# A change to a kernel

A Trainium2 kernel in raw Bass. Each change is traced through the code before it is run; then its result is given, and at the end why.

## The inputs

From the reference program:

~~~python
D_MODEL = 1024
BATCH = 1
SEQ = 256
DEPTH = 2
GRID_W = 64
CTX_LEN = 256
RET_HEADS = 4
RET_DK = 128
RET_DV = 256
RET_CHUNK = 128
RET_GAMMA_EXP0 = 5
NA_HEADS = 8
NA_DH = 64
NA_KH_MAX = 8
NA_KW = 16
FOU_GROUPS = 4
FOU_DG = 128
N_BRANCH = 3
D_FF = 2816
ROPE_BASE = 10000.0
LN_EPS = 1e-6
RET_QK_W = RET_HEADS * RET_DK
RET_V_W = RET_HEADS * RET_DV
NA_W = NA_HEADS * NA_DH
FOU_W = FOU_GROUPS * FOU_DG
SPLIT_SIZES = (RET_QK_W, RET_QK_W, RET_V_W, RET_V_W, NA_W, NA_W, NA_W, FOU_W, N_BRANCH * D_MODEL)
SPLIT_POINTS = tuple(sum(SPLIT_SIZES[:i + 1]) for i in range(len(SPLIT_SIZES) - 1))
D_IN = sum(SPLIT_SIZES)
DEEPNORM_ALPHA = (2 * DEPTH) ** 0.25
DEEPNORM_BETA = (8 * DEPTH) ** -0.25
kernel_name = 'hybrid_retention_natten_fnet_prefix_trunk'
~~~

The reference program's inputs, by name, type and shape:

~~~text
x: float32 [1, 256, 1024]
c: float32 [1, 1024]
ctx: float32 [1, 256, 1024]
c_ctx: float32 [1024]
ada_w: float32 [2, 1024, 9216]
ada_b: float32 [2, 9216]
ln_w: float32 [2, 3, 1024]
ln_b: float32 [2, 3, 1024]
ffa_w1: float32 [2, 1024, 2816]
ffa_w3: float32 [2, 1024, 2816]
ffa_w2: float32 [2, 2816, 1024]
mix_w_in: float32 [2, 1024, 8192]
ret_decay_logit: float32 [2, 2, 4]
ret_gn_w: float32 [2, 1024]
ret_gn_b: float32 [2, 1024]
ret_w_out: float32 [2, 1024, 1024]
na_rpb: float32 [2, 8, 15, 31]
na_w_out: float32 [2, 512, 1024]
fou_w_out: float32 [2, 512, 1024]
mix_w_o: float32 [2, 1024, 1024]
ffb_w1: float32 [2, 1024, 2816]
ffb_w3: float32 [2, 1024, 2816]
ffb_w2: float32 [2, 2816, 1024]
~~~

## The kernel

This version passes the check below. Parts that the changes do not touch are left out, as marked.

~~~python
import itertools
from contextlib import ExitStack
import concourse.bass as bass
from concourse import mybir
F32 = mybir.dt.float32
F32R = mybir.dt.float32r
ALU = mybir.AluOpType
ACT = mybir.ActivationFunctionType
AXX = mybir.AxisListType.X
P = 128
D = 1024
KD = D // P
SEQ = CTX = 256
TOK = SEQ + CTX
NT = TOK // P
LT = SEQ // P
DEPTH = 2
FF = 2816
KF = FF // P
GRID_W = 64
ROWS = SEQ // GRID_W
RH, DK, DV = 4, 128, 256
NH, DH = 8, 64
FG = 4
RPB_R, RPB_C = 15, 31
TAB = 128
EPS = 1e-6
ALPHA = float((2 * DEPTH) ** 0.25)
C_RQ, C_RK, C_RV, C_RG = 0, 512, 1024, 2048
C_NQ, C_NK, C_NV, C_FU, C_GT = 3072, 3584, 4096, 4608, 5120
RING = 4
TAIL = RING
UN = 1024
# ... lines 34 to 41 stand in the diff
        return [(p, 0, SEQ) for p in range(KF)]
# ... lines 43 to 52 stand in the diff
        nonlocal u
        at[name] = u
        u += n
    put("first", N_FIRST)
    for l in range(DEPTH):
        two = 2 if l < DEPTH - 1 else 1
        put(("w13", 3 * l), 2 * len(ffn_steps(3 * l)))
        put(("w2", 3 * l), 2 * KF)
        put(("ret_in", l), len(ret_steps(l)))
        put(("rv", l), 8)
        put(("fu", l), 4)
        put(("na_in", l), 2 * 4)
        put(("nv", l), 4)
# ... lines 66 to 71 left out
def trunk(nc, io, out):
    AT = plan()
    END = AT["end"]
    ctx = ExitStack()
    with ctx:
        def sem(name):
            return ctx.enter_context(nc.semaphore(name))
        def sb(name, shape, dt=F32, scope=ctx):
            return scope.enter_context(nc.sbuf_tensor(name, shape, dt))
        ps = ctx.enter_context(nc.psum_tensor("ps", [P, 8, 512], F32))
# ... lines 82 to 85 left out
        swap = sb("swap", [P, P])
        ropeC = sb("ropeC", [P, SEQ])
        ropeS = sb("ropeS", [P, SEQ])
# ... lines 89 to 120 left out
        with Scope() as s:
            rv = sb("rv", [P, NT, RH * DV], scope=s)
# ... lines 123 to 126 left out
        with Scope() as s:
            nkq = sb("nkq", [P, 2, 4, TOK], scope=s)
            nv = sb("nv", [P, NT, NH * DH], scope=s)
# ... lines 130 to 137 left out
        with Scope() as mix:
            rgz = sb("rgz", [P, KD, TOK], scope=mix)
            with Scope() as s:
                kq = sb("kq", [P, 8, TOK], scope=s)
# ... lines 142 to 145 left out
                rq2 = sb("rq2", [P, 2, SEQ], scope=s)
# ... lines 147 to 163 left out
        tab = nc.dram_tensor("rpb_table", [DEPTH, NH, RPB_R, TAB], F32).ap()
        loaded = [sem(f"loaded{i}") for i in range(RING)]
        w_rounded, w_split, unit_done = sem("w_rounded"), sem("w_split"), sem("unit_done")
# ... lines 167 to 171 left out
        ada_step, adab_turned, adab_copied, adab_ready = [sem(n) for n in ("ada_step", "adab_turned", "adab_copied", "adab_ready")]
        gbias_in, first_mm, ada_mm, gate_ready, mods_ready = [sem(n) for n in ("gbias_in", "first_mm", "ada_mm", "gate_ready", "mods_ready")]
        y_tile, ln_in, post_stat, post_rstd, x_ready = [sem(n) for n in ("y_tile", "ln_in", "post_stat", "post_rstd", "x_ready")]
# ... lines 175 to 178 left out
        in_copied, rv_copied, nv_copied = sem("in_copied"), sem("rv_copied"), sem("nv_copied")
        rg_sig, rg_silu = sem("rg_sig"), sem("rg_silu")
        rope_mm, rope_done = sem("rope_mm"), sem("rope_done")
        dec_arg, dec_exp, dec_ready = sem("dec_arg"), sem("dec_exp"), sem("dec_ready")
        rv_tile, nv_tile, r_score, r_prob, r_out, r_sq, r_var, r_vare, r_rstd, r_diag, r_spread, r_taken, r_used, r_fin = [
            sem(n) for n in ("rv_tile", "nv_tile", "r_score", "r_prob", "r_out", "r_sq", "r_var", "r_vare", "r_rstd", "r_diag", "r_spread", "r_taken", "r_used", "r_fin")]
# ... lines 185 to 190 left out
        g_sig, g_sum = sem("g_sig"), sem("g_sum")
        dve_step, pool_step = sem("dve_step"), sem("pool_step")
        stored = sem("stored")
        def tiles(i):
            return NT if i < SUBS - 2 else LT
        def htiles(i):
            return NT if i < SUBS - 1 else LT
        def post0(i):
            return sum(tiles(j) for j in range(i))
        def pre0(i):
            return sum(htiles(j) for j in range(i))
# ... lines 202 to 208 stand in the diff
        def in_banks(i):
            return [h_bank(i, t) + j for t in range(LT) for j in range(2)]
        def free_bank(i, n):
            return OUT_BANKS[i][n]
        def mid(l):
            return TOK if l < DEPTH - 1 else SEQ
        ffns = [i for i in range(SUBS) if i % 3 != 1]
        def ff0(i):
            return sum(len(ffn_steps(j)) for j in ffns if j < i)
        def half_step(i, p, half):
            if i == SUBS - 1 or p >= HEAD:
                return p
            return p if half == 0 else KF + p
        def stage0(i):
# ... lines 223 to 233 stand in the diff
        f_items = [[(gr, s) for gr in range(FG) for s in range(2 if l < DEPTH - 1 else 1)] for l in range(DEPTH)]
        r0 = [0, len(r_items[0])]
        n0 = [0, len(n_items[0])]
# ... lines 237 to 239 left out
        def streams(i):
            return 2 if tiles(i) == NT else 1
        def early(l):
            return 2 // (len(r_items[l]) // RH)
        def key_n(item):
            return TOK if item[1] == 0 else CTX
        def chunks(i):
            if i < 0:
                return [(0, 0)]
            return [(i, 2)] + ([(i + 1, 0), (i + 1, 1)] if i + 1 < SUBS else [])
# ... lines 250 to 260 left out
        def load_bias(queue, l, h):
            for r in range(ROWS):
                row = (l * NH + h) * RPB_R + 7 - r
                src = bass.AP(tab.tensor, offset=row * TAB, ap=[[1, GRID_W], [TAB, ROWS], [1, GRID_W]])
# ... lines 265 to 269 left out
        def _(sp):
            def unit(u, src):
                if u >= N_FIRST + RING:
                    sp.wait_ge(w_split, u - RING + 1)
                elif u >= RING:
                    sp.wait_ge(unit_done, u - RING + 1)
                s = u % RING
                k = src.shape[1]
                sp.dma_start(raw[:, s, :].rearrange("p (k n) -> p k n", k=k), src).then_inc(loaded[s], 16)
# ... lines 279 to 285 left out
            def gate_bias(i):
# ... lines 287 to 289 left out
                sp.dma_start(gbias[:], io["ada_b"][i // 3, c:c + D].partition_broadcast(P)).then_inc(gbias_in, 16)
# ... lines 291 to 297 left out
            def ln_params(i):
                if i % 3 == 1:
                    sp.wait_ge(unit_done, AT["wo", i // 3])
# ... lines 301 to 305 left out
            def ffn(i):
# ... lines 307 to 312 left out
                pace = FFN_ADA if i + 1 < SUBS else LAST_ADA
# ... lines 314 to 326 left out
            def mixer(l):
# ... lines 328 to 330 left out
                for n, (r, lo, hi) in enumerate(ret_steps(l)):
                    c0 = C_RG if r < KD else C_RK - KD * P if r < 12 else C_RQ - 12 * P
# ... lines 333 to 350 left out
                for h in range(2, NH):
                    sp.wait_ge(n_max, n0[l] + len(n_items[l]) // NH * (h - 1))
# ... lines 353 to 373 left out
            for t in range(LT):
                sp.wait_ge(x_ready, post0(SUBS - 1) + t + 1)
# ... lines 376 to 378 left out
        def _(act):
            A = nc.scalar
            def rounded(u):
# ... lines 382 to 385 left out
                act.wait_ge(unit_done, u - RING + 1)
                A.activation(wh[:, s, :], raw[:, s, :], ACT.Copy).then_inc(w_rounded, 1)
            def normalise(i, t):
                act.wait_ge(pre_rstd, pre0(i) + t + 1)
                if t >= LT:
                    act.wait_ge(h_lo, pre0(i) + t - LT + 1)
                A.activation(tB[:, t % 2], x[:, t], ACT.Identity, scale=mv[:, 1, t, 2:3],
                             bias=mv[:, 1, t, 3:4]).then_inc(pre_norm, 1)
            def modulate(i, t):
                act.wait_ge(mods_ready, 2 * (i + 1))
                act.wait_ge(h_turned, pre0(i) + t + 1)
                b = h_bank(i, t)
                y = ps[:, b:b + 2].rearrange("p a n -> p (a n)").rearrange("p (k n) -> p k n", k=KD)
                s = t // LT
                for k in range(KD):
                    ins = A.activation(tB[:, t % 2, k * P:(k + 1) * P], y[:, k], ACT.Identity, scale=modT[:, i % 2, 1, k, s:s + 1],
                                       bias=modT[:, i % 2, 0, k, s:s + 1])
                ins.then_inc(h_mod, 1)
                act.wait_ge(h_mod, pre0(i) + t + 1)
                A.activation(hh[:, :, t * P:(t + 1) * P], tB[:, t % 2].rearrange("p (k n) -> p k n", k=KD),
                             ACT.Copy).then_inc(h_hi, 1)
            def stage(i, u, src, n, q):
                sh_ = (stage_m if i % 3 == 1 else stage_f)[0]
                half, k0 = divmod(q, n)
                if q >= TAIL:
                    act.wait_ge(unit_done, u + q - TAIL + 1)
# ... lines 412 to 415 left out
                A.activation(sh_[:, q % TAIL], src[:, k0, half * SEQ:(half + 1) * SEQ], ACT.Copy).then_inc(stage_hi, 1)
# ... lines 417 to 429 left out
            def begin(i, u):
# ... lines 431 to 439 left out
                else:
                    for t in range(LT):
                        normalise(i, t)
                        for j in range(2):
                            rounded(u + 2 * t + j)
                modulate(i, 0)
                modulate(i, 1)
            def ffn(i):
                u, m = AT["w13", i], ff0(i)
                B, steps = in_banks(i), ffn_steps(i)
                for q, (p, lo, hi) in enumerate(steps):
                    v, j = u + 2 * q, q % 2
                    if i == 0:
                        if q == 0:
                            normalise(i, 2)
# ... lines 455 to 474 stand in the diff
                f, b = 2 * l * RH + h, (2 * l + 1) * RH + h
                act.wait_ge(dec_arg, RH * l + h + 1)
                if RH * l + h >= 1:
# ... lines 478 to 481 left out
            def retention(l):
# ... lines 483 to 486 left out
                for t in range(len(items)):
# ... lines 488 to 490 left out
                    A.activation(rq2[:], ps[:, 4 + t % 3].rearrange("p (a n) -> p a n", a=2), ACT.Square).then_inc(r_sq, 1)
# ... lines 492 to 516 left out
                        A.copy(ah[:, pr, 0:N], ps[:, 4 + pr % 2, 0:N]).then_inc(n_hi, 1)
            def mixer(l):
                i, N = 3 * l + 1, mid(l)
# ... lines 520 to 531 stand in the diff
                act.dma_start(dft_d[:], io["k_dft_d"]).then_inc(dft_in, 16)
                act.dma_start(dft_n[:], io["k_dft_n"]).then_inc(dft_in, 16)
                for p in range(4):
                    act.wait_ge(in_copied, 4 + in0[l] + max(n for n, (r, a, b) in enumerate(ret_steps(l)) if r // 2 == p) + 1)
# ... lines 536 to 541 left out
                u = AT["rv", l]
# ... lines 543 to 548 left out
                for t, (gr, s) in enumerate(f_items[l]):
                    act.wait_ge(f_two, f0[l] + t + 1)
                    A.copy(fh[:, gr, s * SEQ:(s + 1) * SEQ], ps[:, 6 + t % 2, 0:SEQ]).then_inc(f_hi, 1)
# ... lines 552 to 558 left out
                for t in range(NT):
                    act.wait_ge(*((nv_tile, (NT - 1) * l + t + 1) if t < NT - 1 else (unit_done, u + 4)))
                    A.copy(nv[:, t], ps[:, t]).then_inc(nv_copied, 1)
# ... lines 562 to 565 left out
                def gate(v, mm, w):
                    act.wait_ge(unit_done, v + 2 * w + 1)
                    act.wait_ge(g_sum, 40 * l + 5 * mm + 2 * w + 1)
                    A.activation(sg[:, w, 0:N], ps[:, (0, 2, 5)[w], 0:N], ACT.Sigmoid).then_inc(g_sig, 1)
                for mm in range(KD):
# ... lines 571 to 578 left out
                    if mm == KD - 1:
                        act.wait_ge(unit_done, v + 4)
# ... lines 581 to 584 left out
            act.sem_inc(g_sig, 3)
# ... lines 586 to 598 left out
            for dst, name in ((flip, "k_flip"), (swap, "k_swap"), (ropeC, "k_rope_c"), (ropeS, "k_rope_s"), (wmask, "k_wmask")):
                act.dma_start(dst[:], io[name]).then_inc(const_in, 16)
# ... lines 601 to 604 left out
            act.wait_ge(pad_in, 16 * DEPTH)
            for l in range(DEPTH):
                act.dma_start(tab[l].rearrange("h r c -> (h r) c"), pad[:, l, :]).then_inc(tab_in, 16)
            act.wait_ge(tab_in, 16 * DEPTH)
# ... lines 609 to 621 left out
        def _(pool):
# ... lines 623 to 628 left out
            def rstd(which, t, done):
# ... lines 630 to 637 left out
                G.tensor_scalar(m[:, 3:4], m[:, 3:4], -1.0, None, ALU.mult).then_inc(done, 1)
# ... lines 639 to 665 left out
        def _(dve):
# ... lines 667 to 701 left out
            def take_mods(s, w, bank, scale):
# ... lines 703 to 706 left out
                V.scalar_tensor_tensor(out=modT[:, s % 2, w, :, 0:ns], in0=y[:, :, 0:ns], scalar=scale, in1=b, op0=ALU.mult,
                                       op1=ALU.add).then_inc(mods_ready, 1)
            def turned_mods(i, w):
# ... lines 710 to 720 left out
                V.tensor_tensor(m, m, b, ALU.add).then_inc(mods_ready, 1)
            def next_mods(i, w, bank):
                dve.wait_ge(ada_mm, ada_sums(i + 1) - 1 + w)
                take_mods(i + 1, w, bank, float(DV))
            def stats(src, which, t, done):
                for k in range(2):
                    ins = V.bn_stats(st[:, which, t % 2, 6 * k:6 * k + 6], src[:, k * 512:(k + 1) * 512])
                link(ins)
                V.bn_aggr(mv[:, which, t, 0:2], st[:, which, t % 2, 0:12]).then_inc(done, 1)
            def residual(i, t):
# ... lines 731 to 742 stand in the diff
                link(V.scalar_tensor_tensor(out=a, in0=x[:, t], scalar=ALPHA, in1=a, op0=ALU.mult, op1=ALU.add))
                stats(a, 0, t, post_stat)
            def front(i, t):
                a = tA[:, t % 2]
                dve.wait_ge(post_rstd, post0(i - 1) + t + 1)
                link(V.scalar_tensor_tensor(out=a, in0=a, scalar=mv[:, 0, t, 0:1], in1=lnw[:], op0=ALU.subtract, op1=ALU.mult))
                V.scalar_tensor_tensor(out=x[:, t], in0=a, scalar=mv[:, 0, t, 2:3], in1=lnb[:], op0=ALU.mult,
                                       op1=ALU.add).then_inc(x_ready, 1)
                if i < SUBS and t < htiles(i):
                    dve.wait_ge(x_ready, post0(i - 1) + t + 1)
                    stats(x[:, t], 1, t, pre_stat)
            def rest(i, t):
                dve.wait_ge(h_hi, pre0(i) + t + 1)
                V.tensor_tensor(hl[:, :, t * P:(t + 1) * P], tB[:, t % 2].rearrange("p (k n) -> p k n", k=KD),
                                f(hh[:, :, t * P:(t + 1) * P]), ALU.subtract).then_inc(h_lo, 1)
            def first_norm():
                ada(-1, 0)
                dve.wait_ge(x_in, 16 * NT)
# ... lines 761 to 765 left out
                dve.wait_ge(adab_turned, DEPTH)
                V.tensor_copy(adaT[:].rearrange("p l r -> p (l r)"), ps[:, 6, 0:DEPTH * 72]).then_inc(adab_copied, 1)
                dve.wait_ge(adab_copied, 1)
                for l in range(DEPTH):
# ... lines 770 to 772 left out
                dve.wait_ge(unit_done, N_FIRST)
# ... lines 774 to 776 left out
                for j in range(RING):
                    split(N_FIRST + j)
                for t in range(LT):
# ... lines 780 to 785 stand in the diff
                        for t in range(LT):
                            rest(i, t)
                    return
                residual(i, 0)
                residual(i, 1)
                front(i, 0)
                front(i, 1)
                if i < SUBS:
                    for j in range(RING):
                        split(u + j)
                    for t in range(LT):
                        rest(i, t)
            def stage(i, src, n, q):
# ... lines 799 to 803 left out
            def down(i, u, src, n):
                for q in range(TAIL, n * (2 if both(i) else 1)):
                    split(u + q)
                    stage(i, src, n, q)
                    if both(i):
                        k0 = q - n
                        if k0 == 4:
                            residual(i + 1, 0)
                        if k0 == (6 if n == KF else 5):
                            residual(i + 1, 1)
                        if k0 == (8 if n == KF else 6):
                            front(i + 1, 0)
                        if k0 == (10 if n == KF else 7):
                            front(i + 1, 1)
                        if k0 == 16:
                            rest(i + 1, 0)
                        if k0 == 18:
                            rest(i + 1, 1)
            def ffn(i):
# ... lines 823 to 829 stand in the diff
                    if i == 0:
# ... lines 831 to 847 stand in the diff
                    V.tensor_tensor(g[:, p, lo:hi], sgb, ps[:, B[2 * j + 1], lo:hi], ALU.mult).then_inc(ff_mul, 1)
                    if q == gate_step:
                        for st in range(streams(i)):
                            b0 = free_bank(i, st)
                            take_gates(i, st, (b0, b0 + 1))
                    if i + 1 < SUBS and q in (17, 22):
                        turned_mods(i, (q - 17) // 5)
                    for _ in range(pace[q]):
                        ada(i, n)
# ... lines 857 to 866 stand in the diff
                ff_, bb = 2 * l * RH + h, (2 * l + 1) * RH + h
                d = dec[:, h % 2, 0:2]
                link(V.tensor_scalar(d, dist[:, 0], small[:, 5, ff_:ff_ + 1], None, ALU.mult))
                V.scalar_tensor_tensor(out=d, in0=dist[:, 1], scalar=small[:, 5, bb:bb + 1], in1=d, op0=ALU.mult,
# ... lines 871 to 875 left out
            def retention(l):
                items, b = r_items[l], r0[l]
                per = len(items) // RH
                def probs(t):
# ... lines 880 to 889 left out
                    V.scalar_tensor_tensor(out=rp[:, t % 2, 0:n], in0=y, scalar=float(DK ** -0.5), in1=dec[:, h % 2, 0:n],
                                           op0=ALU.mult, op1=ALU.mult).then_inc(r_prob, 1)
# ... lines 892 to 908 left out
                def finish(t):
# ... lines 910 to 915 left out
                    V.tensor_tensor(w, w, ro[:], ALU.mult).then_inc(r_fin, 1)
# ... lines 917 to 932 left out
            def attention(l, N):
                items, b = n_items[l], n0[l]
                per = len(items) // NH
                def invert(t):
# ... lines 937 to 940 left out
                    V.tensor_scalar(jd[:, t % 3], flip[:] if items[t][1] == 0 else ident[:], nmax[:, t % 3, 3:4], None,
                                    ALU.mult).then_inc(n_jd, 1)
                def maximum(t):
# ... lines 944 to 951 left out
                    V.tensor_scalar(nmax[:, t % 3, 1:2], nmax[:, t % 3, 0:1], -1.0, None, ALU.mult).then_inc(n_max, 1)
# ... lines 953 to 963 left out
            def copy_in(dst, u, idx):
                dve.wait_ge(unit_done, u + 1)
                V.tensor_copy(dst, ps[:, idx % 4, 0:dst.shape[-1]]).then_inc(in_copied, 1)
            def mixer(l):
# ... lines 968 to 994 stand in the diff
                    V.tensor_tensor(w, w, rp[:, p % 2].rearrange("p a n -> p (a n)").rearrange("p (a n) -> p a n", a=2)[:, :, 0:N],
                                    ALU.mult).then_inc(rg_silu, 1)
                decays(l)
                u = AT["rv", l]
                for k in range(KD - TAIL):
                    split(u + 4 + k)
                for t in range(NT):
                    if t < NT - 1:
                        dve.wait_ge(rv_tile, (NT - 1) * l + t + 1)
                    else:
                        dve.wait_ge(unit_done, u + KD)
# ... lines 1006 to 1008 left out
                    link(V.tensor_scalar(m, m, 1.0 / DV, None, ALU.mult))
# ... lines 1010 to 1015 left out
                for t in range(len(f_items[l]) + 1):
# ... lines 1017 to 1021 left out
                    if t >= 1:
                        gr, s = f_items[l][t - 1]
                        dve.wait_ge(f_hi, f0[l] + t)
                        V.tensor_tensor(fl[:, gr, s * SEQ:(s + 1) * SEQ], ps[:, 6 + (t - 1) % 2, 0:SEQ],
                                        f(fh[:, gr, s * SEQ:(s + 1) * SEQ]), ALU.subtract).then_inc(f_lo, 1)
# ... lines 1027 to 1031 left out
                for j in range(4):
                    split(u + 4 + j + 4)
                    dve.wait_ge(unit_done, u + 4 + j + 1)
# ... lines 1035 to 1039 left out
                    ins.then_inc(in_copied, 1)
# ... lines 1041 to 1052 left out
                for mm in range(KD):
                    v, q = u + 5 * mm, 5 + 40 * l + 5 * mm
                    z = rgz[:, mm, 0:N]
                    def gated(w, out, bank, uu):
                        dve.wait_ge(g_sig, 3 + 24 * l + 3 * mm + w + 1)
                        dve.wait_ge(unit_done, v + uu)
                        V.tensor_tensor(out, sg[:, w, 0:N], ps[:, bank, 0:N], ALU.mult).then_inc(g_sum, 1)
# ... lines 1060 to 1064 left out
                    for n, (w, bank) in enumerate(((1, 3), (2, 4))):
                        if n:
                            split(v + 8)
                            if mm == KD - 1:
                                for t in range(TAIL):
                                    stage(i, rgz, KD, t)
                        gated(w, sg[:, w, 0:N], bank, 4)
                        dve.wait_ge(g_sum, q + 2 + 2 * n)
                        V.tensor_tensor(z, z, sg[:, w, 0:N], ALU.add).then_inc(g_sum, 1)
                        dve.wait_ge(g_sum, q + 3 + 2 * n)
# ... lines 1075 to 1081 stand in the diff
                down(i, AT["wo", l], rgz, KD)
            dve.sem_inc(ff_mul, 2)
            dve.sem_inc(in_copied, 4)
# ... lines 1085 to 1087 left out
            V.tensor_tensor(c2[:], c2[:], c2s, ALU.mult).then_inc(c_silu, 1)
# ... lines 1089 to 1093 left out
            link(V.tensor_tensor(small[:, 2], small[:, 1], small[:, 3], ALU.mult))
            link(V.tensor_tensor(small[:, 3], small[:, 2], small[:, 2], ALU.mult))
            link(V.tensor_scalar(small[:, 4], small[:, 3], 1.0 / 15, None, ALU.mult))
# ... lines 1097 to 1112 left out
        def _(pe):
            T = nc.tensor
# ... lines 1115 to 1120 left out
            def form_a(u, bank, src, n, kts=KD, row=0, last=True, n0=0):
                s = u % RING
                if row == 0:
                    ready(u)
                for kt in range(kts):
                    c = (row + kt) * P
                    ins = three(ps[:, bank, n0:n], (wh[:, s, c:c + P], wl[:, s, c:c + P]),
                                (src[0][:, kt, n0:n], src[1][:, kt, n0:n]), kt == 0, kt == kts - 1)
                if last:
                    ins.then_inc(unit_done, 1)
            def first(u):
# ... lines 1132 to 1136 left out
                ins.then_inc(unit_done, 1)
            def ada_gates(i, st, banks):
                pe.wait_ge(ada_step, ada_ops[ada0(i) + KD])
                for h in range(2):
                    T.matmul(ps[:, banks[h], :], mean256[:], acc[:, st, h * 512:(h + 1) * 512], start=True, stop=True).then_inc(ada_mm, 1)
            def ada_mods(i, w, bank):
                pe.wait_ge(ada_step, ada_ops[ada0(i) + (w + (2 if i >= 0 else 1)) * KD])
                for k in range(KD):
                    for st in range(htiles(i + 1) // LT):
                        c = 2 * (w * KD + k) + st
                        ins = T.matmul(ps[:, bank, c:c + 1], acc[:, st, k * P:(k + 1) * P], mean256[:, 0:1], start=True, stop=True)
                ins.then_inc(ada_mm, 1)
# ... lines 1149 to 1154 left out
            def turn(i, t):
                b = h_bank(i, t)
                pe.wait_ge(pre_norm, pre0(i) + t + 1)
                for k in range(KD):
                    ins = T.transpose(ps[:, b + k // 4, (k % 4) * P:(k % 4 + 1) * P], tB[:, t % 2, k * P:(k + 1) * P], ident[:])
                ins.then_inc(h_turned, 1)
            def down(i, u, n):
                sh_, sl_ = stage_m if i % 3 == 1 else stage_f
                l = i // 3
                def product(q, t, first=False, last=False):
                    s, c = (u + q) % RING, t % LT * P
                    a = (sh_[:, q % TAIL, c:c + P], sl_[:, q % TAIL, c:c + P])
                    for h in range(2):
                        w = slice(h * 512, (h + 1) * 512)
                        ins = three(ps[:, OUT_BANKS[i][t] + h, :], a, (wh[:, s, w], wl[:, s, w]), first, last)
                    return ins
                def staged(q):
                    pe.wait_ge(w_split, u + q + 1)
# ... lines 1173 to 1200 stand in the diff
                        if k0 == 10:
                            turn(i + 1, 0)
                        if k0 == 12:
                            turn(i + 1, 1)
# ... lines 1205 to 1214 stand in the diff
                pe.wait_ge(h_lo, pre0(i) + LT)
                for q, (p, lo, hi) in enumerate(ffn_steps(i)):
                    v, j = u + 2 * q, q % 2
                    if hi == TOK and lo == 0:
# ... lines 1219 to 1226 stand in the diff
                            ada_gates(i, st, (b0, b0 + 1))
                    if i + 1 < SUBS and q == 17:
                        pe.wait_ge(gate_ready, gate_halves(i + 1))
                        ada_turns(i, 0)
                    if i + 1 < SUBS and q == 22:
                        pe.wait_ge(mods_ready, 2 * i + 3)
                        ada_turns(i, 1)
                    form_a(v + 1, B[2 * j + 1], src, hi, n0=lo)
                pe.wait_ge(gate_ready, gate_halves(i + 1))
# ... lines 1236 to 1242 stand in the diff
                    for kk in range(kt_per):
                        kt = k * kt_per + kk
                        a = (hh[:, kt, t * P:(t + 1) * P], hl[:, kt, t * P:(t + 1) * P])
                        for h in range(width_ // 512):
                            w = slice(kk * 512 + h * 512, kk * 512 + (h + 1) * 512)
                            ins = three(ps[:, t * (width_ // 512) + h, :], a, (wh[:, s, w], wl[:, s, w]),
                                        kt == 0, kt == KD - 1)
# ... lines 1250 to 1259 stand in the diff
                        ins = product(k, t)
                        if t == NT - 1:
                            ins.then_inc(unit_done, 1)
                        elif k == n - 1:
                            ins.then_inc(tile_done, 1)
                    if t in between:
                        between[t]()
            def retention(l):
                items, b = r_items[l], r0[l]
                def scores(t):
# ... lines 1270 to 1272 left out
                    for j, kt in enumerate(range(NT) if s == 0 else range(LT, NT)):
                        ins = T.matmul(ps[:, 2 * (t % 2) + j // 2, (j % 2) * SEQ:(j % 2 + 1) * SEQ],
# ... lines 1275 to 1302 left out
                pe.wait_ge(rv_copied, NT * l + 1)
                scores(0)
                pe.wait_ge(rv_copied, NT * (l + 1))
                for t in range(len(items) + 2):
# ... lines 1307 to 1314 left out
                    if t == len(items):
                        pe.wait_ge(r_prob, b + t)
                        pe.wait_ge(in_copied, in0[l] + 1 + RET[l])
                        form_a(AT["fu", l], 0, (hh, hl), mid(l))
            def attention(l):
                items, b = n_items[l], n0[l]
                per = len(items) // NH
                def scores(t):
# ... lines 1323 to 1327 left out
                    T.matmul(ps[:, SCORE_BANKS[t % 3], 0:key_n(items[t])], nkq[p0:p0 + DH, 1, h // 2, c:c + P],
                             nkq[p0:p0 + DH, 0, h // 2, s * SEQ:TOK], start=True, stop=True).then_inc(n_score, 1)
# ... lines 1330 to 1337 left out
                def values(t):
# ... lines 1339 to 1345 left out
                    for j, kt in enumerate(kts):
                        ins = T.matmul(ps[p0:p0 + DH, 4 + pr % 2, c:c + P], nv[:, kt, h * DH:(h + 1) * DH],
# ... lines 1348 to 1356 left out
            def mixer(l):
                i, N, src = 3 * l + 1, mid(l), (hh, hl)
                c0 = in0[l] + 1
                def inputs(u, idx, n):
# ... lines 1361 to 1398 stand in the diff
                            pe.wait_ge(dft_in, 32 * (l + 1))
                        for a in range(2):
                            c = s * SEQ + a * P
                            ins = T.matmul(ps[:, 4 + t % 2, a * SEQ:(a + 1) * SEQ], fu[:, gr, c:c + P], dft_d[:], start=True, stop=True)
                        ins.then_inc(f_one, 1)
                    if t >= 1:
# ... lines 1405 to 1408 left out
                        for a in range(2):
                            for part in range(2):
                                ins = T.matmul(ps[:, 6 + v % 2, 0:SEQ], fA[:, v % 2, a, part * P:(part + 1) * P],
# ... lines 1412 to 1422 stand in the diff
                attention(l)
                u = AT["merge", l]
                for mm in range(KD):
# ... lines 1426 to 1441 stand in the diff
                    form_a(v + 3, 3, (ah, al), N, kts=4, last=False)
# ... lines 1443 to 1449 stand in the diff
                first(u)
            pe.wait_ge(ident_in, 16)
            pe.wait_ge(adab_in, 16 * DEPTH)
            for l in range(DEPTH):
                T.transpose(ps[:, 6, l * 72:(l + 1) * 72], adarow[:, l, :], ident[0:72, 0:72]).then_inc(adab_turned, 1)
            for u in range(RING, N_FIRST):
                first(u)
            turn(0, 0)
            turn(0, 1)
            ada_mods(-1, 0, 1)
            pe.wait_ge(mods_ready, 2)
            pe.wait_ge(adab_copied, 1)
            for l in range(DEPTH):
# ... lines 1463 to 1465 left out
def constants():
# ... lines 1467 to 1474 left out
    swap = np.zeros((P, P), f32)
    C, S = np.zeros((P, SEQ), f32), np.zeros((P, SEQ), f32)
# ... lines 1477 to 1495 left out
    both = np.stack([np.cos(ang) * s, -np.sin(ang) * s], 1).astype(f32)
# ... lines 1497 to 1510 left out
def kernel(**inputs):
# ... lines 1512 to 1516 left out
    both = [("na_fou_w_out", np.concatenate([inputs["na_w_out"], inputs["fou_w_out"]], axis=1))]
# ... lines 1518 to 1525 left out
~~~

## The check

Each version is built for the chip and then run in the instruction-level simulator with its race detector on. The run must end, and the outputs must be finite and agree with the reference within bounds. A version can fail by a data race, a semaphore race, a deadlock, NaN or inf, wrong values, a read of memory that it has not written, or a refusal by the build. The simulator fills memory that was never written with NaN and refuses most reads of bytes that still belong to an earlier tile.

## Change 1, to the kernel above

~~~diff
--- before.py
+++ after.py
@@ -34,8 +34,8 @@
 SUBS = 3 * DEPTH
 AR = 2
 HEAD = 7
-FFN_ADA = (0,) * HEAD + (2, 1, 2, 1, 2) * 3 + (0,) * HEAD
-LAST_ADA = (2, 1, 2, 1, 2) + (0,) * (KF - 5)
+FFN_ADA = (0,) * HEAD + (2, 2, 2, 2, 0) * 3 + (0,) * HEAD
+LAST_ADA = (1,) * KD + (0,) * (KF - KD)
 N_FIRST = KD
 def ffn_steps(i):
     if i == SUBS - 1:
@@ -43,10 +43,16 @@
     return ([(p, 0, SEQ) for p in range(HEAD)] + [(p, 0, TOK) for p in range(HEAD, KF)] +
             [(p, SEQ, TOK) for p in range(HEAD)])
 def ret_steps(l):
-    first = [(r, 0, SEQ) for r in (*range(KD), *range(12, 16))] + [(r, 0, TOK) for r in range(8, 12)]
-    if l == DEPTH - 1:
-        return first
-    return first + [(r, SEQ, TOK) for r in (*range(KD), *range(12, 16))]
+    first = [(r, 0, SEQ) for r in (*range(KD), *range(12, 16), *range(8, 12))]
+    return first + [(r, SEQ, TOK) for r in ((*range(KD), *range(12, 16)) if l < DEPTH - 1 else ())] + [(r, SEQ, TOK) for r in range(8, 12)]
+def ret_slots(l):
+    out, j = [], 0
+    for n, (r, lo, hi) in enumerate(ret_steps(l)):
+        out.append(("unit", n, r, lo, hi))
+        if KD + 2 <= n < KD + 10:
+            out.append(("rope", j, ret_steps(l)[n - 2][0] - KD))
+            j += 1
+    return out
 def plan():
     at, u = {}, 0
     def put(name, n):
@@ -202,7 +208,7 @@
         def both(i):
             return tiles(i) == NT
         def y_tiles(i):
-            return sum(not both(j) for j in range(i))
+            return i
         OUT_BANKS = ((6, 0, 2, 4), (6, 0, 2, 4), (2, 4, 6, 0), (6, 0, 2, 4), (6, 0), (2, 4))
         def h_bank(i, t):
             return OUT_BANKS[i - 1][t] if i else (2, 4, 6, 0)[t]
@@ -223,11 +229,7 @@
             return sum((KF if j % 3 != 1 else KD) * (2 if both(j) else 1) for j in range(i))
         RET = [len(ret_steps(l)) for l in range(DEPTH)]
         in0 = [0, RET[0] + 12]
-        rope_rows = [[(n, r - KD) for n, (r, a, b) in enumerate(ret_steps(l)) if r >= KD and a == 0] for l in range(DEPTH)]
-        X_UNITS = 12
-        def rope_at(l, n):
-            late = [max(m + 1, X_UNITS) for m, k in rope_rows[l]]
-            return [j for j in range(8) if late[j] == n]
+        X_UNITS = 16
         r_items = [[(h, s) for h in range(RH) for s in range(2 if l < DEPTH - 1 else 1)] for l in range(DEPTH)]
         n_items = [[(h, s, q) for h in range(NH) for s in range(2 if l < DEPTH - 1 else 1) for q in range(LT)]
                    for l in range(DEPTH)]
@@ -455,20 +457,16 @@
                             normalise(i, 3)
                         if q in (1, 2):
                             modulate(i, q + 1)
-                    elif htiles(i) == NT:
-                        if q == 4:
-                            normalise(i, 2)
-                        if q == 5:
-                            normalise(i, 3)
-                            modulate(i, 2)
-                        if q == 6:
-                            modulate(i, 3)
+                    elif htiles(i) == NT and q in (3, 5):
+                        normalise(i, 2 + q // 4)
                     if q >= len(steps) - TAIL:
                         stage(i, AT["w2", i], g, KF, q - (len(steps) - TAIL))
                     rounded(v + 4)
                     act.wait_ge(unit_done, v + 1)
                     act.wait_ge(ff_mul, m + q + 1)
                     A.activation(sgf[:, j, lo:hi], ps[:, B[2 * j], lo:hi], ACT.Sigmoid).then_inc(ff_sig, 1)
+                    if i and htiles(i) == NT and q in (3, 5):
+                        modulate(i, 2 + q // 4)
                     rounded(v + 5)
                 down(i, AT["w2", i], g, KF)
             def decay(l, h):
@@ -520,12 +518,13 @@
                 u = AT["ret_in", l]
                 for j in range(RET[l]):
                     rounded(u + 4 + j)
+                    if j == 6:
+                        normalise(i, 2)
                     if j == 7:
-                        normalise(i, 2)
-                    if j == 9:
+                        modulate(i, 2)
+                    if j == 8:
                         normalise(i, 3)
-                        modulate(i, 2)
-                    if j == 11:
+                    if j == 12:
                         modulate(i, 3)
                 act.wait_ge(h_lo, pre0(i + 1))
                 act.dma_start(dist[:], io["k_dist"]).then_inc(dist_in, 16)
@@ -731,12 +730,10 @@
                 k, a, b = i - 1, tA[:, t % 2], OUT_BANKS[i - 1][t]
                 u, n = (AT["wo", k // 3], KD) if k % 3 == 1 else (AT["w2", k], KF)
                 dve.wait_ge(ln_in, 32 * i)
-                if both(k):
-                    dve.wait_ge(unit_done, u + n * (1 + t // LT))
-                elif t == 0:
+                if t == (LT if both(k) else 0):
                     dve.wait_ge(y_tile, y_tiles(k) + 1)
                 else:
-                    dve.wait_ge(unit_done, u + n)
+                    dve.wait_ge(unit_done, u + n * (1 + t // LT))
                 dve.wait_ge(gate_ready, gate_halves(i))
                 link(V.scalar_tensor_tensor(out=a, in0=ps[:, b:b + 2].rearrange("p a n -> p (a n)"),
                                             scalar=1.0 if k % 3 == 1 else 0.5, in1=gateB[:, t // LT], op0=ALU.mult, op1=ALU.mult))
@@ -780,6 +777,7 @@
                     rest(0, t)
             def begin(i, u):
                 if both(i - 1):
+                    residual(i, 2)
                     for j in range(RING):
                         split(u + j)
                     if i % 3 == 2:
@@ -823,7 +821,7 @@
                 u, m = AT["w13", i], ff0(i)
                 B, steps = in_banks(i), ffn_steps(i)
                 n_ada, n = KD * len(chunks(i)), 0
-                pace, gate_step = (FFN_ADA, 12) if i + 1 < SUBS else (LAST_ADA, 5)
+                pace, gate_step = (FFN_ADA, 12) if i + 1 < SUBS else (LAST_ADA, 9)
                 for q, (p, lo, hi) in enumerate(steps):
                     v, j = u + 2 * q, q % 2
                     sgb = sgf[:, j, lo:hi]
@@ -831,17 +829,19 @@
                         if q in (4, 5):
                             rest(i, q - 2)
                     elif htiles(i) == NT:
-                        if q in (0, 1):
-                            residual(i, q + 2)
-                        if q in (2, 3):
-                            front(i, q)
-                        if q in (6, 7):
-                            rest(i, q - 4)
+                        if q == 0:
+                            residual(i, 3)
+                        if q in (1, 3):
+                            front(i, 2 + q // 2)
+                        if q == 4:
+                            rest(i, 2)
                     if q >= len(steps) - TAIL:
                         stage(i, g, KF, q - (len(steps) - TAIL))
                     split(v + 4)
                     dve.wait_ge(ff_sig, m + q + 1)
                     V.tensor_tensor(sgb, sgb, ps[:, B[2 * j], lo:hi], ALU.mult).then_inc(ff_gate, 1)
+                    if i and htiles(i) == NT and q == 6:
+                        rest(i, 3)
                     split(v + 5)
                     dve.wait_ge(ff_gate, m + q + 1)
                     dve.wait_ge(unit_done, v + 2)
@@ -857,10 +857,10 @@
                         n += 1
                 assert n == n_ada
                 down(i, AT["w2", i], g, KF)
-            def rope(l, j):
-                t = kq[:, rope_rows[l][j][1], 0:SEQ]
+            def rope(l, j, k, bank):
+                t = kq[:, k, 0:SEQ]
                 dve.wait_ge(rope_mm, 8 * l + j + 1)
-                V.tensor_tensor(rq2[:, j % 2], ps[:, 4 + j % 2, 0:SEQ], ropeS[:], ALU.mult)
+                V.tensor_tensor(rq2[:, j % 2], ps[:, bank, 0:SEQ], ropeS[:], ALU.mult)
                 link(V.tensor_tensor(t, t, ropeC[:], ALU.mult))
                 V.tensor_tensor(t, t, rq2[:, j % 2], ALU.add).then_inc(rope_done, 1)
             def dec_first(l, h):
@@ -968,27 +968,26 @@
                 i, N = 3 * l + 1, mid(l)
                 u = AT["ret_in", l]
                 B = in_banks(i)
-                for n, (r, lo, hi) in enumerate(ret_steps(l)):
+                for n, slot in enumerate(ret_slots(l)):
+                    bank = B[n % 4]
+                    if slot[0] == "rope":
+                        rope(l, slot[1], slot[2], bank)
+                        continue
+                    _, n, r, lo, hi = slot
                     if n == 0:
-                        residual(i, 2)
+                        residual(i, 3)
                     if n == 2:
-                        residual(i, 3)
-                    if n == 4:
                         front(i, 2)
-                    if n == 6:
+                    if n == 5:
                         front(i, 3)
-                    if n == 11:
+                    if n == 10:
                         rest(i, 2)
-                    if n == 12:
+                    if n == 14:
                         rest(i, 3)
                     split(u + n + 4)
                     dst = rgz[:, r, lo:hi] if r < KD else kq[:, r - KD, lo:hi]
                     dve.wait_ge(unit_done, u + n + 1)
-                    V.tensor_copy(dst, ps[:, B[n % 4], lo:hi]).then_inc(in_copied, 1)
-                    for j in rope_at(l, n):
-                        rope(l, j)
-                for j in rope_at(l, RET[l]):
-                    rope(l, j)
+                    V.tensor_copy(dst, ps[:, bank, lo:hi]).then_inc(in_copied, 1)
                 for p in range(4):
                     dve.wait_ge(rg_sig, 4 * l + p + 1)
                     w = rgz[:, 2 * p:2 * p + 2, 0:N]
@@ -1075,7 +1074,7 @@
                     if mm == 3:
                         next_mods(i, 0, 6)
                     if mm == 7:
-                        next_mods(i, 1, 7)
+                        next_mods(i, 1, 2)
                     else:
                         for n in range(2):
                             ada(i, MERGE_ADA + 2 * mm + n)
@@ -1173,28 +1172,15 @@
                     pe.wait_ge(stage_lo, stage0(i) + q + 1)
                 if i % 3 == 1:
                     pe.wait_ge(g_sum, 5 + 40 * l + 5 * (KD - 1) + 1)
-                if not both(i):
-                    for q in range(n - TAIL):
-                        staged(q)
-                        for t in range(LT):
-                            ins = product(q, t, first=q == 0)
-                        ins.then_inc(unit_done, 1)
-                    for t in range(LT):
-                        for q in range(n - TAIL, n):
-                            if t == 0:
-                                staged(q)
-                            ins = product(q, t, last=q == n - 1)
-                            if t:
-                                ins.then_inc(unit_done, 1)
-                            elif q == n - 1:
-                                ins.then_inc(y_tile, 1)
-                    return
-                for q in range(2 * n):
+                    pe.wait_ge(mods_ready, 2 * (i + 1) + 1)
+                total = 2 * n if both(i) else n
+                for q in range(total - TAIL):
                     half, k0 = divmod(q, n)
                     staged(q)
                     if q == n:
                         if i % 3 == 1:
                             pe.wait_ge(g_sum, 5 + 40 * (l + 1))
+                            pe.wait_ge(mods_ready, 2 * (i + 2))
                         else:
                             pe.wait_ge(ff_mul, 2 + ff0(i) + len(ffn_steps(i)))
                     if n == KF and half:
@@ -1205,10 +1191,20 @@
                     for t in range(LT * half, LT * half + LT):
                         ins = product(q, t, first=k0 == 0, last=k0 == n - 1)
                     ins.then_inc(unit_done, 1)
+                t0 = LT if both(i) else 0
+                for t in range(t0, t0 + LT):
+                    for q in range(total - TAIL, total):
+                        if t == t0:
+                            staged(q)
+                        ins = product(q, t, last=q == total - 1)
+                        if t > t0:
+                            ins.then_inc(unit_done, 1)
+                        elif q == total - 1:
+                            ins.then_inc(y_tile, 1)
             def ffn(i):
                 u, m = AT["w13", i], ff0(i)
                 B, src = in_banks(i), (hh, hl)
-                gate_step = 12 if i + 1 < SUBS else 5
+                gate_step = 12 if i + 1 < SUBS else 9
                 if i % 3 == 2:
                     turn(i, 0)
                     turn(i, 1)
@@ -1219,8 +1215,8 @@
                         pe.wait_ge(h_lo, pre0(i + 1))
                     pe.wait_ge(ff_mul, m + q + 1)
                     form_a(v, B[2 * j], src, hi, n0=lo)
-                    if htiles(i) == NT and q in ((1, 2) if i == 0 else (4, 5)):
-                        turn(i, q + 1 if i == 0 else q - 2)
+                    if htiles(i) == NT and q in ((1, 2) if i == 0 else (3, 5)):
+                        turn(i, q + 1 if i == 0 else 2 + q // 4)
                     if q == gate_step:
                         for st in range(streams(i)):
                             b0 = free_bank(i, st)
@@ -1236,7 +1232,7 @@
                 if i + 1 < SUBS:
                     pe.wait_ge(mods_ready, 2 * (i + 2))
                 down(i, AT["w2", i], KF)
-            def token_form(u, n, width_, tile_done, between={}):
+            def token_form(u, n, width_, tile_done, order, banks_free, between={}):
                 kt_per = UN // width_
                 def product(k, t):
                     s = (u + k) % RING
@@ -1250,10 +1246,14 @@
                     return ins
                 for k in range(n - TAIL):
                     ready(u + k)
-                    for t in range(NT):
+                    for t in order:
+                        if k == 0:
+                            banks_free(t)
                         ins = product(k, t)
                     ins.then_inc(unit_done, 1)
                 for t in range(NT):
+                    if n == TAIL:
+                        banks_free(t)
                     for k in range(n - TAIL, n):
                         if t == 0:
                             ready(u + k)
@@ -1361,38 +1361,45 @@
                     for j in range(4):
                         pe.wait_ge(in_copied, c0 + idx + j)
                         form_a(u + j, j, src, n)
-                def rope(j):
-                    m, k = rope_rows[l][j]
-                    pe.wait_ge(in_copied, c0 + 3 + m + 1)
-                    if j >= 2:
-                        pe.wait_ge(rope_done, 8 * l + j - 1)
-                    T.matmul(ps[:, 4 + j % 2, 0:SEQ], swap[:], kq[:, k, 0:SEQ], start=True, stop=True).then_inc(rope_mm, 1)
                 u = AT["ret_in", l]
-                B = in_banks(i)
+                B, slots = in_banks(i), ret_slots(l)
                 pe.wait_ge(h_lo, pre0(i) + LT)
-                for n, (r, lo, hi) in enumerate(ret_steps(l)):
+                for m, slot in enumerate(slots):
+                    if m >= 4:
+                        before = slots[m - 4]
+                        if before[0] == "unit":
+                            pe.wait_ge(in_copied, c0 + 3 + before[1] + 1)
+                        else:
+                            pe.wait_ge(rope_done, 8 * l + before[1] + 1)
+                    if slot[0] == "rope":
+                        _, j, k = slot
+                        pe.wait_ge(in_copied, c0 + 3 + KD + j + 1)
+                        T.matmul(ps[:, B[m % 4], 0:SEQ], swap[:], kq[:, k, 0:SEQ], start=True, stop=True).then_inc(rope_mm, 1)
+                        continue
+                    _, n, r, lo, hi = slot
                     if n == X_UNITS:
                         pe.wait_ge(h_lo, pre0(i + 1))
-                    pe.wait_ge(in_copied, c0 + n)
-                    form_a(u + n, B[n % 4], src, hi, n0=lo)
-                    if n in (8, 10):
-                        turn(i, n // 2 - 2)
-                    for j in rope_at(l, n):
-                        rope(j)
-                for j in rope_at(l, RET[l]):
-                    rope(j)
-                pe.wait_ge(in_copied, c0 + 3 + RET[l])
-                pe.wait_ge(rope_done, 8 * (l + 1))
-                token_form(AT["rv", l], KD, D, rv_tile)
+                    form_a(u + n, B[m % 4], src, hi, n0=lo)
+                    if n == 7:
+                        turn(i, 2)
+                    if n == 11:
+                        turn(i, 3)
+                def rv_banks(t):
+                    if t in (0, 3):
+                        pe.wait_ge(in_copied, c0 + 3 + RET[l])
+                        pe.wait_ge(rope_done, 8 * (l + 1))
+                def nv_banks(t):
+                    pe.wait_ge(in_copied, c0 + 3 + RET[l] + 8 + t + 1)
+                token_form(AT["rv", l], KD, D, rv_tile, (1, 2, 0, 3), rv_banks)
                 retention(l)
                 for j in range(1, 4):
                     pe.wait_ge(in_copied, c0 + RET[l] + j)
                     form_a(AT["fu", l] + j, j, src, N)
-                pe.wait_ge(in_copied, c0 + 3 + RET[l] + 4)
                 pe.wait_ge(r_fin, r0[l] + len(r_items[l]))
                 for t in range(len(f_items[l]) + 1):
                     if t < len(f_items[l]):
                         gr, s = f_items[l][t]
+                        pe.wait_ge(in_copied, c0 + 3 + RET[l] + gr + 1)
                         if t >= 2:
                             pe.wait_ge(f_onec, f0[l] + t - 1)
                         else:
@@ -1412,11 +1419,11 @@
                                                dft_n[:, a, part, :], start=a + part == 0, stop=a + part == 2)
                         ins.then_inc(f_two, 1)
                 u = AT["na_in", l]
+                pe.wait_ge(in_copied, c0 + 3 + RET[l] + 4)
                 inputs(u, RET[l] + 4, TOK)
                 inputs(u + 4, RET[l] + 8, N)
-                pe.wait_ge(in_copied, c0 + 3 + RET[l] + 12)
                 pe.wait_ge(f_lo, f0[l] + len(f_items[l]))
-                token_form(AT["nv", l], 4, 512, nv_tile,
+                token_form(AT["nv", l], 4, 512, nv_tile, range(NT), nv_banks,
                            {1 + st: lambda st=st: ada_gates(i, st, (6 - 2 * st, 7 - 2 * st)) for st in range(streams(i))})
                 pe.wait_ge(nv_copied, NT * (l + 1))
                 pe.wait_ge(gate_ready, gate_halves(i + 1))
@@ -1426,16 +1433,14 @@
                     v, sgn, smn = u + 5 * mm, 24 * l + 3 * mm, 40 * l + 5 * mm
                     pe.wait_ge(g_sig, sgn + 1)
                     form_a(v, 0, src, N)
-                    if mm == 3:
-                        ada_mods(i, 0, 6)
-                    if mm == 7:
-                        ada_mods(i, 1, 7)
                     pe.wait_ge(g_sum, smn + 1)
                     if mm == 0:
                         pe.wait_ge(o_lo, 2 * (l + 1))
                     form_a(v + 1, 1, (oh, ol), N)
                     pe.wait_ge(g_sig, sgn + 2)
                     form_a(v + 2, 2, src, N)
+                    if mm == 3:
+                        ada_mods(i, 0, 6)
                     pe.wait_ge(g_sum, smn + 4)
                     if mm == 0:
                         pe.wait_ge(n_lo, 4 * (l + 1))
@@ -1443,7 +1448,8 @@
                     form_a(v + 3, 4, (fh, fl), N, kts=4, row=4)
                     pe.wait_ge(g_sig, sgn + 3)
                     form_a(v + 4, 5, src, N)
-                pe.wait_ge(mods_ready, 2 * (i + 2))
+                pe.wait_ge(g_sig, 24 * l + 3 * (KD - 1) + 5)
+                ada_mods(i, 1, 2)
                 down(i, AT["wo", l], KD)
             pe.wait_ge(c_silu, 1)
             for u in range(RING):
~~~

### Trace

1. Hunks in order.
 - `FFN_ADA`, `LAST_ADA`: the pace of `ada`.
 - `ret_steps` splits rows 8..11; `ret_slots` is new.
 - `y_tiles(k)` becomes k.
 - `rope_rows` and `rope_at` go; `X_UNITS` = 16.
 - ACT ffn and mixer: places of `normalise`/`modulate`.
 - DVE `residual`: waits on `y_tile`/`unit_done`. `begin`: adds `residual(i, 2)`. ffn and mixer: places of residual, front, rest, and slot banks for rope. `next_mods(i, 1, 2)`: bank 7 becomes 2.
 - PE `down`: one tail for both shapes, with `mods_ready` waits. ffn: turns at 3 and 5, last gate step 9. `token_form`: `order` and `banks_free`. mixer: slots, per-group Fourier waits, moved `ada_mods`.

2. Pace. `FFN_ADA` has 7+15+7 = 29 entries for 22+7 = 29 steps, sum 24 = 8*3 chunks. `LAST_ADA` has 22 entries, sum 8 = one chunk. So `assert n == n_ada` holds. Before q=12 the DVE has done 2+2+2+2+0 = 8, before q=17 16, before q=22 24; PE needs 8, 16 and 24 there. In the last ffn 8 are done by q=7 and the gate is at 9. SP's load lines are left out, but two consecutive steps with pace 2 occurred in the old tuple too, where its groups meet.

3. Counts. `RET` = [32, 20]. In the first 16 steps rows 0..7, 12..15, 8..11 cover columns 0:256; for l=0 then 12 with SEQ:TOK, and 4 more for rows 8..11; for l=1 only the 4. `copy_in` uses `idx % 4`; bank j in `inputs` still agrees. `ret_slots` puts a rope after n = 10..17, eight ropes, with k from step n-2 = 8..15: 4,5,6,7,0,1,2,3. The l=1 list reaches n=19, so all eight exist.

4. Does rope j read its row after it is copied? `in_copied` is 4+in0 before the layer and `c0 + 3 + n + 1` after unit n, as c0 = in0+1. PE waits `c0 + 3 + KD + j + 1`, unit 8+j. DVE rewrites kq only after `rope_mm`. Closed.

5. Slot banks. B = [6,7,0,1] for i=1 and i=4. Slots m<4 have no bank wait; the last accesses there are the turns and ACT's modulate of tiles 0 and 1, behind `h_lo, pre0(i) + LT`. For m>=4 PE waits for slot m-4. Trips: m=11 is rope 0, before it m=7 is unit 7; m=15 is rope 2, before it m=11 is rope 0, wait `rope_done` 8l+1; m=25 is rope 7, before it m=21 is rope 5. Both engines index the same list. The bank read is the first of rope's three DVE instructions, and `rope_done` is on the third, after a `link`. Closed.

6. Can the mixer's start deadlock? DVE: residual 3 at n=0, front 2 at n=2, front 3 at n=5. ACT: normalise 2 after `rounded(u+10)`; PE turn 2 after unit 7; ACT modulate 2 after `rounded(u+11)`, which wants unit 7 done. Normalise 3 at j=8 wants front 3, reached with units 0..4 done. PE turn 3 comes after unit 11, whose split is at DVE n=7. Modulate 3 at j=12 wants unit 12 done: split at DVE n=8, bank slot m=14 after m=10, unit 10. DVE's n=10 `rest(i, 2)` needs only modulate 2. DVE's n=14 `rest(i, 3)` needs modulate 3; units 13 and 14 do not depend on it. PE waits for all `h_lo` at n=16, later than DVE's n=14. `split(u+18)` in that trip needs unit 14, whose slot m=18 follows m=14, unit 12. No cycle. Units 16 onward alone read columns of tiles 2 and 3.

7. `y_tile`. Each `down` raises it once, at q = total-1 of t0, so k earlier subs give k. When both: tiles 0,1 wait `unit_done` u+n, reached in the main loop since 2n-4 is 40 or 12, above n; tile 2 waits `y_tile`; tile 3 waits u+2n. Otherwise tile 0 waits `y_tile`, tile 1 u+n. Closed.

8. The tail needs four weights and four staged slices at once: q = 40..43 (or 12..15) fill slots q%4. Staging 43 wants unit 39 done, given in the main loop. Weights of 43 want unit 39 as well. `q == n` (22 or 8) lies inside 40 or 12, and the turns at k0 = 10 and 12 lie below 18. DVE's rest at k0=18 needs ACT's modulate; ACT's `down` lines are left out, but anything ACT can await there through `rounded(u+q)` is at most unit 39.

9. `residual(i, 2)` now precedes the splits in `begin`. PE's tail needs nothing of the next sub, so `y_tile` arrives. It reads OUT_BANKS tile 2 (2,3 or, for k=2, 6,7) while PE writes tile 3 (4,5 or 0,1): different banks. tA[0] was last read by `front(i, 0)`, earlier on DVE and waited on by `x_ready`. Order of statistics stays post 2, post 3, pre 2, pre 3, so the unseen Pool order is not disturbed.

10. ffn 2 and 3. DVE: residual 3 at q=0, fronts at 1 and 3, rest 2 at 4, rest 3 at 6. At q=3 ACT normalises 2, then `rounded(v+4)` needs unit v; PE turns 2 between v and v+1; ACT modulates after the sigmoid, then `rounded(v+5)` needs unit v+1, which was split at q=1. DVE's split of v+5 waits for that, with no loop back. q=5 is alike. PE wants `h_lo` at q=7; DVE's q=6 rest needs only h_hi. Turn banks: 2..5 for i=2 against B = 6,7,0,1; 6,7,0,1 for i=3 against B = 2..5. Closed.

11. `token_form` for rv: tiles 1 and 2 write banks 2..5, whose last readers are modulate 2 and 3, behind the `h_lo` of n=16; rope no longer uses 4,5. Tiles 0 and 3 write 0,1,6,7 and wait for all copies and ropes. `unit_done` sits on tile 3, the last in the order. For nv, n = TAIL, so `banks_free(t)` runs in the second loop: bank t waits for the copy of idx RET+8+t. Before attention all 12 copies have been awaited at t=3.

12. Fourier: item gr waits `c0+3+RET+gr+1`, the copy of idx RET+gr, and that is the row it reads. All four are awaited before `inputs`.

13. `ada_mods(i, 1, 2)`: is bank 2 free? Its reader is ACT's gate w=1. The wait is 24l+21+5 = 24l+26 = 3+24l+21+2, w=1 of mm=7 done. DVE's `gated` reads banks 3 and 4, and by position bank 1, never 2. The 24 ada chunks end with DVE's mm=6. DVE's `next_mods` stands after its mm=7 sums, which need only units already formed. No cycle.

14. Next use of these banks: `down` first half writes 6,7,0,1 after `mods_ready` 2(i+1)+1 (bank 6 read) and the g_sum of w=0 (bank 1). The second half writes 2..5 after `mods_ready` 2(i+2) and all sums. For i=4 bank 2 is next written by the gates of ffn 5, after `h_lo`, which follows ACT's wait on `mods_ready`. That closes the removed wait.

15. Nothing found fails. The riskiest new access is the rope product in a rotating B bank, closed by the m-4 waits on `in_copied` and `rope_done`; next is bank 2 in step 13, closed by the `g_sig` wait. The left-out SP, ACT `down` and Pool lines leave some residual doubt. The forecast is a pass.

Verdict before the run: it passes the check (chance of passing: 85 in 100).

### Result

The version passed the check. It also gave the right result on a Trainium2 chip.

## Why change 1 passed

A near version failed with a data race:

~~~text
PsumBankConflict: PSUM bank conflict (core 0): PE WRITE(ps) and the earlier Activation READ(ps) both use PSUM bank 2, partitions 0-31, and nothing orders them: the earlier instruction is Activation instruction #517 and engine PE is only synchronized with Activation instructions through #513.
Prior Instruction I-2903 : ACT Activation wait:S[g_sum]>=38 out=[dt.float32@sg_set+512:[[1536, 128], [1, 512]]] in=[dt.float32@ps_set+1024:[[4096, 128], [1, 512]], 0, 1, 0] func=ActivationFunctionType.Sigmoid  update:S[g_sig]++1
[cut]
~~~

From that version to this one:

~~~diff
--- before.py
+++ after.py
@@ -1449,4 +1449,5 @@
                     pe.wait_ge(g_sig, sgn + 3)
                     form_a(v + 4, 5, src, N)
+                pe.wait_ge(g_sig, 24 * l + 3 * (KD - 1) + 5)
                 ada_mods(i, 1, 2)
                 down(i, AT["wo", l], KD)
~~~

The riskiest place is the end of the merge, where `ada_mods(i, 1, 2)` makes PE write PSUM bank 2. The last other user of that bank is ACT's gate, which reads `(0, 2, 5)[w]` at w=1. For mm=7 that gate waits `40 * l + 5 * mm + 2 * w + 1`, which is 38 at l=0. The message shows exactly this instruction: `wait:S[g_sum]>=38`, input at `ps_set+1024`, bank 2.

`g_sig` starts from `act.sem_inc(g_sig, 3)`. PE's last `g_sig` wait in the loop is `sgn + 3` = 24, which is w=2 of mm=6. The w=1 sigmoid of mm=7 brings the count to 26, so the near version wrote bank 2 with nothing ordering it after that read. The added `pe.wait_ge(g_sig, 24 * l + 3 * (KD - 1) + 5)` is 26 at l=0 and 50 at l=1, precisely that read.

The rule is the message's: accesses by two engines to one PSUM bank on the same partitions must be ordered. The Trainium skill's PSUM page agrees: such an overlap raises `PSUM_COLLISION`, a hardware error. The near version on a chip: not run.

Afterwards `down` waits for `mods_ready` before it reuses bank 6. At l=0 it waits again at `q == n`, before bank 2. At l=1 `down` has no second half and does not write bank 2; the gates of ffn 5 write it next, behind `h_lo`, which follows ACT's wait on `mods_ready`. So the removed wait is replaced.

The trace in hindsight. The forecast was right. Step 13 decided it: it named ACT's w=1 gate as the reader of bank 2 and counted 24l+26 = 3+24l+21+2. The near message confirms that reader at l=0 through `g_sum` 38, and the count is the one in the added wait. That the merge loop's last ada calls are at mm=6 is printed, but step 13's count of 24 chunks by then rests on the unprinted `MERGE_ADA`. Step 2's pace rests on left-out SP lines and step 8's staging on left-out ACT lines. The pass settles both doubts for this build, as well as the slot order of step 6.

To carry over. When a PE write is moved to another PSUM bank, find the last read or write of that bank by each of the other engines and check that a semaphore value PE has waited for, initial increments included, covers that very access.
